# A change to a kernel

A Trainium2 kernel in raw Bass. Each change is traced through the code before it is run; then its result is given, and at the end why.

## The inputs

From the reference program:

~~~python
D_MODEL = 1024
BATCH = 1
SEQ = 256
DEPTH = 1
PLE_DIM = 256
HEAD_DIM = 64
A_Q_HEADS = 8
A_KV_HEADS = 2
A_GROUP = A_Q_HEADS // A_KV_HEADS
A_WINDOW = 128
B_HEADS = 8
B_PATTERNS = ((128, 1), (512, 4), (2048, 16))
N_HEADS_TOTAL = A_Q_HEADS + B_HEADS
A_Q = A_Q_HEADS * HEAD_DIM
A_KV = A_KV_HEADS * HEAD_DIM
B_W = B_HEADS * HEAD_DIM
D_IN = A_Q + 2 * A_KV + 3 * B_W
D_MIX = A_Q + B_W
D_FF = 2816
NUM_BUCKETS = 32
MAX_DISTANCE = 2048
BLOCK = 128
EPS = 1e-6
NEG_INF = -1e30
DEPTH_2 = 2
CTX_LEN = 256
GRID_W = 64
N_HEADS = 8
N_KV_HEADS = 2
KV_GROUP = N_HEADS // N_KV_HEADS
HEAD_DIM_2 = 128
ATTN_WIDTH = N_HEADS * HEAD_DIM_2
KV_WIDTH = N_KV_HEADS * HEAD_DIM_2
ROPE_AXIS_DIM = HEAD_DIM_2 // 2
ROPE_THETA = 10000.0
Q_BLOCK = 128
HYENA_WIDTH = D_MODEL // 2
HYENA_PROJ = 3 * HYENA_WIDTH
SHORT_CONV = 3
FILTER_EMB = 33
FILTER_BANDS = (FILTER_EMB - 1) // 2
FILTER_HIDDEN = 64
FILTER_OUT_GAIN = 0.05
DECAY_TARGET = 1e-2
FAST_DECAY_PCT = 0.3
SLOW_DECAY_PCT = 1.5
def setup_inputs(seed=0):
    out = dict(first_inputs(seed))
    for name, value in second_inputs(seed + 1).items():
        if name != "x":
            out[name + "_2"] = value
    return out
def setup_inputs(seed=0):
    import zlib
    import numpy as np
    out = dict(_drawn_inputs(seed))
    spreads = {}
    factors = {'sinks': 8.0,
     'ffn2_post_g': 3.675,
     'ple_pre_g': 4.846,
     'ctx_2': 3.844,
     'b_mod_2': 4.042,
     'q_norm_2': 8.0,
     'k_norm_2': 8.0,
     'conv_b_2': 8.0,
     'filt_freq_2': 3.848}
    for name, (base, spread) in spreads.items():
        noise = np.random.default_rng([zlib.crc32(name.encode()), seed]).standard_normal(out[name].shape)
        drawn = base * np.exp(spread * noise) if base else spread * noise
        out[name] = jnp.asarray(drawn.astype(out[name].dtype))
    for name, factor in factors.items():
        out[name] = (out[name] * factor).astype(out[name].dtype)
    return out
~~~

## The kernel

This version passes the check below. Parts that the changes do not touch are left out, as marked.

~~~python
from contextlib import ExitStack
import numpy as np
import concourse.bass as bass
from concourse import mybir
F32 = mybir.dt.float32
F32R = mybir.dt.float32r
ALU = mybir.AluOpType
ACT = mybir.ActivationFunctionType
AX = mybir.AxisListType
P = 128
D = 1024
KT = D // P
TX = 256
TB = 2 * TX
# ... lines 15 to 39 left out
def shape_tables():
# ... lines 41 to 57 left out
    col = np.tile(np.arange(64, dtype=np.float32), TX // 64)
    inv = (np.float32(10000.0) ** (-np.arange(0, 64, 2, dtype=np.float32) / np.float32(64))).astype(np.float32)
    ang = np.concatenate([row[:, None] * inv, col[:, None] * inv], axis=-1)
# ... lines 61 to 162 left out
def two_blocks_kernel(nc, d):
    with ExitStack() as ctx:
        sems = {}
        def S(name):
            if name not in sems:
                sems[name] = ctx.enter_context(nc.semaphore(name))
            return sems[name]
# ... lines 170 to 218 left out
        HSQ = at("HSQ", [P, 2, TB], 192 * K)
# ... lines 220 to 223 left out
        FW4 = [at("FW40", [FH, 2 * HW], A + 36 * K), at("FW41", [FH, 2 * HW], 120 * K)]
        DEC = [at("DEC0", [P, 2, HW], A + 32 * K), at("DEC1", [P, 2, HW], 124 * K)]
        HF = [at("HF0", [P, 2, 2, HW], A + 40 * K), at("HF1", [P, 2, 2, HW], 132 * K)]
        FWS = [at("FWS0", [FH, 2, HW], A + 44 * K), at("FWS1", [FH, 2, HW], 136 * K)]
        HBR = [at("HBR0", [1, HW], 138 * K), at("HBR1", [1, HW], 140 * K)]
        ZF = [at("ZF0", [FE, TX], A + 31 * K), at("ZF1", [FE, TX], 136 * K)]
        FW = [[at(f"FW{l}{i}", [FE if i == 0 else FH, FH], off + 256 * i) for i in range(3)] for l, off in enumerate((129 * K, 137 * K))]
        FU = [at("FU0", [FH, 4, TX], A + 24 * K), at("FU1", [FH, 4, TX], 132 * K)]
        HA = [at("HA0", [FH, 3, TX], A + 28 * K), at("HA1", [FH, 3, TX], 128 * K)]
        HY = at("HY", [P, 12, TB], A + 24 * K)
        YS = at("YS", [P, 2, CTILES, TX], A + 32 * K)
        VTT = [at("VTT0", [P, 2, HW], 128 * K), at("VTT1", [P, 2, HW], 140 * K)]
        UD = at("UD", [P, 2, 2, HT, P], A + 24 * K)
        A2HI, A2LO = at("A2HI", [P, KT, TB], A + 16 * K, F32R), at("A2LO", [P, KT, TB], A + 32 * K, F32R)
        MG = at("MG", [P, KT, TB], A)
        YF, OUTS = at("YF", [P, KT, TX], A + 16 * K), at("OUTS", [P, 2, D], A + 24 * K)
        GU = at("GU", [P, RING, 2, TX], 192 * K)
        SIL = at("SIL", [P, RING, TB], 192 * K)
        SG = at("SG", [P, 2, 2, TB], 192 * K)
# ... lines 243 to 250 stand in the diff
            t = at(name, shape, small[0])
            small[0] += (4 * int(np.prod(shape[1:])) + 31) // 32 * 32
            return t
        MOD = sm("MOD", [P, 2, 48, 2])
        GM = sm("GM", [P, 2, 2, 8, 2])
        HG = sm("HG", [P, 2, 8])
        SC = sm("SC", [P, 10 + 8 * 32])
        STD, RC = sm("STD", [P, 32]), sm("RC", [P, 32])
        NM, SMX, RS = sm("NM", [P, 2, 8]), sm("SMX", [P, 2, 8]), sm("RS", [P, 2, 8])
        SINK, SE = sm("SINK", [P, 2, 8]), sm("SE", [P, 2, 8])
        EPSC = sm("EPSC", [P, 2])
        UNUSED = sm("UNUSED", [P, 1])
        PS = ctx.enter_context(nc.psum_tensor("PS", [P, 8, 512], F32))
        bias_rows = nc.dram_tensor("bias_rows", (16, 384), F32).ap()
        spectrum_rows = nc.dram_tensor("spectrum_rows", (P, 8, TX), F32).ap()
        def par(name, first=0, n=1):
            g, row, rows = PAR_AT[name]
            return PAR[:, g, row + first:row + first + n]
        def over_tokens(ap, n):
# ... lines 270 to 297 left out
        def key_squares(layer):
            return HSQ[:, :, :].rearrange("p a (b n) -> p (a b) n", n=TX) if layer == 0 else HY[:, 2 * HT:3 * HT, TX:TB]
        def key_square(layer, kv, t):
            return key_squares(layer)[:, 2 * kv + t // 2, t % 2 * P:t % 2 * P + P]
        def key_root(layer):
            return HSQ[:, 0, 0:TX] if layer == 0 else HY[:, 0, TX:TB]
# ... lines 304 to 316 left out
        def rms_row(n_norm):
            return RT[:, 0:TX] if n_norm in COPIED else PS[:, ROW_BANK[n_norm], 0:TX]
        def grouped(n_norm, t):
            a = TX if n_norm in COPIED else 0
            return RT[:, a:a + 32 * t]
        def grouped_half(n_norm, v):
            a = TX if n_norm in COPIED else 64 * v
            return RT[:, a:a + 64]
# ... lines 325 to 345 left out
        def _(sp):
# ... lines 347 to 349 left out
                for t in range(2):
                    sp.dma_start(half(dst(RAW[:, c % RING, :]), t), half(src, t)).then_inc(S(f"raw{c % RING}"), 16)
            def cols(w, n_first, k=KT, width=2 * P):
                return w.rearrange("(k p) n -> p k n", p=P)[:, :, bass.ds(n_first, width)]
            def by_k(k):
                return lambda r: r.rearrange("p (k n) -> p k n", k=k)
            def mod_load(t):
                if mod_slot(t) >= 5 and mod_turns(t) == 1:
                    sp.wait_ge(S("pe_done"), FIRST["b1_out"])
                elif mod_slot(t) >= 3 and mod_turns(t) == 1:
                    sp.wait_ge(S("pe_done"), FIRST["b1_in"])
                    sp.wait_ge(S("bias_out"), 16)
                elif t == GU_MODS + 17:
                    sp.wait_ge(S("a_pv"), 4)
                if mod_before(t) is not None:
                    sp.wait_ge(S("mod_used"), mod_before(t) + 1)
                layer, r, k = t // MODC, t % MODC // 8, t % 8
                src = d["w_mod_2"][layer][P * k:P * k + P, 2048 * r:2048 * r + 2048]
                sp.dma_start(MRAW[mod_slot(t)][:, :, :], src.rearrange("p (b n) -> p b n", b=4)).then_inc(S(f"mod_raw{mod_slot(t)}"), 16)
            def half_load(h):
                if h == 0:
                    sp.wait_ge(S("y_h"), 4)
                    sp.wait_ge(S("h_ss"), 5)
                    sp.wait_ge(S("h_sum"), 5)
                elif h >= 5:
                    sp.wait_ge(S("mod_used"), MAIN + h - 4)
                k = h // 2
                src = d["w_mod_2"][1][P * k:P * k + P, 2048:4096].rearrange("p (b n) -> p b n", b=4)[:, :, TX * (h % 2):TX * (h % 2) + TX]
                sp.dma_start(MHALF[h % 5][:, :, :], src).then_inc(S(f"mod_raw{h % 5}"), 16)
            def late_load(n):
                if n == 0:
                    sp.wait_ge(S("pe_done"), FIRST["dn0"])
                elif n == 1:
                    sp.wait_ge(S("hs_lo"), 3 * (FT // 2))
                elif n == 5:
                    sp.wait_ge(S("h"), 3 * FT)
                    sp.wait_ge(S("late"), 160)
                elif n == 6:
                    sp.wait_ge(S("pe_done"), FIRST["dn0"])
                src = d["w_mod_2"][1][P * n:P * n + P, 4096:6144]
                sp.dma_start(MLATE[n][:, :, :], src.rearrange("p (b n) -> p b n", b=4)).then_inc(S(f"mod_raw{n}"), 16)
            def gate_up(stage, w, layer=None):
                view = w.rearrange("(k p) (t n) -> p k t n", p=P, t=2)
                def body(i, j, c):
                    if c == 1:
# ... lines 395 to 448 left out
            sp.dma_start(IDENT[:, :], d["ident"]).then_inc(S("in_x"), 16)
# ... lines 450 to 496 left out
        def _(pool):
# ... lines 498 to 529 left out
            def ctx_over_rms(inst):
                pool.wait_ge(S("n_rtc"), inst + 1)
                for k in range(KT):
                    pool.tensor_tensor(SQ2[:, k, TX:TB], X[:, k, TX:TB], RT[:, TX:TB], ALU.mult).then_inc(S("xrc"), 1)
# ... lines 534 to 573 left out
        def _(act):
# ... lines 575 to 609 left out
            def norm_std(n_norm, t):
                act.wait_ge(S("n_ss"), n_norm + 1)
                if n_norm in ROW_BANK:
                    act.activation(grouped(n_norm, t), PS[:, STAT_BANK[n_norm], 0:32 * t], ACT.Sqrt, scale=1.0 / D, bias=EPSC[:, 0:1])\
                       .then_inc(S("n_std"), 1)
                else:
                    act.activation(RT[:, 0:P * t], stat_row(n_norm, t), ACT.Sqrt, scale=1.0 / D, bias=EPSC[:, 0:1])\
                       .then_inc(S("n_std"), 1)
            def root_table():
                act.wait_ge(S("const"), 5)
                act.activation(UNUSED[:, :], EPSC[:, 0:1], ACT.Sqrt)
            def context_row(n_norm):
                act.wait_ge(S("n_bcc"), CTX_DONE[n_norm])
                act.activation(RT[:, TX:TB], PS[:, CTX_BANK[n_norm], 0:TX], ACT.Copy).then_inc(S("n_rtc"), 1)
            def squares(src, dst, ready, ks=range(KT)):
# ... lines 625 to 681 left out
            for inst, (pre, post) in enumerate(((0, 1), (4, 5))):
# ... lines 683 to 685 left out
                for ks in (range(6), range(6, KT)):
                    if ks[0]:
                        root_table()
                    squares(lambda k: acc(k, TX), lambda k: SQ1[:, k, :], lambda k: acc_ready(act, f + "_dn", inst, k, TX), ks)
# ... lines 690 to 713 left out
                for g in range(4):
                    s = g % 2
                    act.wait_ge(S("a_nm"), g + 1)
                    for b in range(8):
                        src = SB1[s][:, b, :] if b < 4 else SB0[s][:, b - 4, :]
                        act.activation(src, src, ACT.Exp, bias=NM[:, s, b:b + 1], accum_out=SMX[:, s, b:b + 1])\
# ... lines 720 to 732 left out
                for part in range(2):
                    for j in (range(3), range(3, 4))[part]:
                        split_w(None, FIRST["b1_out"] + j + AHEAD)
                    squares(lambda k: FB[:, k, :], lambda k: SQ1[:, k, :], lambda k: act.wait_ge(S("f_ev"), k // 2 + 1),
# ... lines 737 to 775 left out
            def modulated(n_norm, inst, which, shift, t, ready, squared=0):
                n = P * t
                squares(lambda k: X[:, k, 0:n], lambda k: SQ2[:, k, 0:n], ready, range(squared, KT))
                norm_std(n_norm, t)
                for k in range(KT):
# ... lines 781 to 783 left out
                    act.activation(AHI2[:, k, 0:TX], SQ2[:, k, 0:TX], ACT.Identity, bias=mod_tile(shift, k, 0))\
# ... lines 785 to 789 left out
            def ctx_modulated(inst, which, shift, ks=range(KT)):
                for k in ks:
                    act.wait_ge(S("xrc"), KT * inst + k + 1)
                    act.activation(SQ2[:, k, TX:TB], SQ2[:, k, TX:TB], ACT.Identity,
                                   scale=GM[:, layer, which, k, 1:2], bias=mod_tile(shift, k, 1)).then_inc(S("xmc"), 1)
                    if k > ks[0]:
                        ctx_hi(inst, k - 1)
                ctx_hi(inst, ks[-1])
            def ctx_hi(inst, k):
                act.wait_ge(S("xmc"), KT * inst + k + 1)
                act.activation(AHI2[:, k, TX:TB], SQ2[:, k, TX:TB], ACT.Copy).then_inc(S("ctx_hi"), 1)
            for layer in range(2):
                nt = TB if layer == 0 else TX
                y_done = 4 if layer == 0 else 6
                if layer == 0:
                    modulated(8, 0, 0, 0, 4, lambda k: (embedding_added(k), act.wait_ge(S("c_ev"), 4)))
                else:
                    root_table()
                    modulated(10, 2, 0, 0, 4, lambda k: act.wait_ge(S("xd"), 2 * (k + 1)))
# ... lines 809 to 815 stand in the diff
                    act.activation(q2, q2, ACT.Identity, scale=par("q_norm_2", layer)).then_inc(S("h_gain"), 1)
                def hyena_tiles(q, m0):
                    if layer == 0 and m0 < HT:
                        act.wait_ge(S("y_tr"), 2)
                    for t in range(2):
                        m = m0 + t
                        act.activation(HY[:, m, 0:nt], win_out(layer, q)[:, t, :], ACT.Identity,
                                       scale=par("conv_w_2", 36 * layer + 12 + m), bias=par("conv_b_2", 12 * layer + m))\
                           .then_inc(S("hy_mid"), 1)
                def turned_out(g):
                    act.wait_ge(S("y_tr"), sum(GROUPS[:layer]) + g + 1)
                    act.activation(VTT[g][:, :, :], PS[:, 4:6, :], ACT.Copy).then_inc(S("y_vt"), 1)
                def odd_part(y):
# ... lines 829 to 835 stand in the diff
                    act.wait_ge(S("y_h"), y_done)
                    for m in range(HT):
# ... lines 838 to 845 stand in the diff
                    grp, h = units[u]
                    s = u % 2
                    act.wait_ge(S("b_nm"), 2 * (u0 + u) + 2)
                    for t in range(2):
                        src = PS[:, 2 * s + t, :] if grp == 0 else PS[:, 2 * s, TX * t:TX * t + TX]
                        n = TB if grp == 0 else TX
                        col = h * tq + 2 * grp + t
                        act.activation(PB[:, s, t, 0:n], src, ACT.Exp, scale=RC[:, col:col + 1],
                                       bias=NM[:, s, t:t + 1], accum_out=SMX[:, s, t:t + 1]).then_inc(S("b_ex"), 1)
                for q, (kind, m0) in enumerate(WIN[layer]):
                    c = FIRST[f"win{layer}"] + q
                    split_w(None, c + AHEAD)
                    if layer == 0 and q == 0:
                        spectrum_out(0, 2)
                        spectrum_out(0, 3)
                    if q == 5 + layer:
                        for g in range(GROUPS[layer]):
                            turned_out(g)
                    if q == KEYS[layer] + 1:
                        key_roots()
                    if layer == 0 and 7 <= q <= 10:
                        odd_part(q - 7)
# ... lines 868 to 873 stand in the diff
                    act.wait_ge(S("pe_done"), c + 1)
                    if kind == "hy":
                        hyena_tiles(q, m0)
                    else:
                        act.activation(QKV[:, m0:m0 + 2, 0:win_n(layer, q)], win_out(layer, q), ACT.Copy).then_inc(S("qkv_ev"), 1)
                    if q == KEYS[layer]:
                        act.wait_ge(S("qkv_ev"), 6 * layer + 1)
                        act.activation(key_squares(layer), QKV[:, 8:10, :].rearrange("p a (b n) -> p (a b) n", n=TX), ACT.Square)\
                           .then_inc(S("h_sq"), 1)
                    if kind == "q":
                        query_pair(m0 // 2)
                    if layer == 1 and q == 0:
                        late_rows(MAIN + HALVES + 8, MROW2)
                    if layer == 1 and q in (1, 2):
                        ctx_modulated(2, 0, 0, range(4 * q - 4, 4 * q))
                for u, (grp, h) in enumerate(units):
                    if layer == 0 and u == len(units) - 2:
                        late_rows(MAIN + HALVES, MROW1)
                    if u and u + 1 < len(units):
# ... lines 893 to 948 left out
                squares(lambda k: X[:, k, 0:nt], lambda k: SQ2[:, k, 0:nt], updated, range(4))
# ... lines 950 to 973 left out
            squares(lambda k: X[:, k, 0:TX], lambda k: SQ1[:, k, :], lambda k: act.wait_ge(S("xd"), 2 * KT + k + 1))
            act.wait_ge(S("n_ss"), 13)
            act.activation(STD[:, 0:2], PS[:, 6, 0:2], ACT.Sqrt, scale=1.0 / D, bias=EPSC[:, 0:1]).then_inc(S("n_std"), 1)
            act.wait_ge(S("n_rt"), 13)
            act.wait_ge(S("out_tr"), 2)
            for a in range(2):
                act.activation(OUTS[:, 1, 512 * a:512 * a + 512], PS[:, OUT_BANK[1][a], :], ACT.Identity, scale=STD[:, 3:4])\
                   .then_inc(S("out_ev1"), 1)
        @block.vector
        def _(dve):
# ... lines 984 to 1001 left out
            def mod_sums(rows, layer, r):
                g, row, _ = PAR_AT["b_mod_2"]
                bias = PAR[:, g, row + 48 * layer:row + 48 * layer + 48].rearrange("p (r b c) -> p r b c", r=3, b=4)
                mods = MOD[:, layer, :, :].rearrange("p (r b c) v -> p r b c v", r=3, b=4)
                for v in range(2):
                    dve.tensor_tensor(mods[:, r, :, :, v], rows[:, :, :, 6 * layer + 2 * r + v], bias[:, r, :, :], ALU.add)\
# ... lines 1008 to 1016 left out
            def network(layer, l):
# ... lines 1018 to 1021 left out
                dve.tensor_scalar(FU[layer][:, 0, :], PS[0:FH, 7, 0:TX], PAR[0:FH, 3, row:row + 1], PAR[0:FH, 3, fr:fr + 1],
# ... lines 1023 to 1060 left out
            def norm_row(n_norm, t):
                dve.wait_ge(S("n_std"), n_norm + 1)
                if n_norm in ROW_BANK:
                    dve.reciprocal(grouped_half(n_norm, 0), grouped_half(n_norm, 0)).then_inc(S("n_rt"), 1)
                    if t == 4:
                        dve.reciprocal(grouped_half(n_norm, 1), grouped_half(n_norm, 1)).then_inc(S("n_rt2"), 1)
                    dve.wait_ge(S("n_bc"), ROWS_DONE[n_norm])
                    if n_norm in COPIED:
                        dve.tensor_copy(RT[:, 0:TX], PS[:, ROW_BANK[n_norm], 0:TX]).then_inc(S("n_copy"), 1)
                        dve.wait_ge(S("n_copy"), COPIED.index(n_norm) + 1)
                    return
                dve.reciprocal(RT[:, 0:P * t], RT[:, 0:P * t]).then_inc(S("n_rt"), 1)
# ... lines 1073 to 1089 left out
            dve.memset(ONES[:, :], 1.0).then_inc(S("const"), 1)
            dve.memset(EPSC[:, 0:1], EPS).then_inc(S("const"), 1)
            dve.memset(EPSC[:, 1:2], EPS * DH2).then_inc(S("const"), 1)
            for n, g in enumerate((0, 2)):
                dve.wait_ge(S("tr_par"), n + 1)
                dve.tensor_copy(PAR[:, g, 0:PAR_USED[g]], PS[:, 4 + n, 0:PAR_USED[g]]).then_inc(S("par_ev"), 1)
# ... lines 1096 to 1099 left out
            dve.wait_ge(S("hi_done"), 1)
            dve.tensor_tensor(WLO[:, 0, CH // 2:], RAW[:, 0, CH // 2:], WHI[:, 0, CH // 2:].bitcast(F32), ALU.subtract)\
               .then_inc(S("lo_done"), 1)
            gained_lo(0, "ffn1_pre_g", range(4, KT))
            split_w(None, 1)
            def later_parameters():
                dve.wait_ge(S("tr_par"), 3)
                for n, g in enumerate((1, 3)):
                    dve.tensor_copy(PAR[:, g, 0:PAR_USED[g]], PS[:, 7, n * P:n * P + PAR_USED[g]]).then_inc(S("par_ev"), 1)
            def embedding_rows():
                dve.wait_ge(S("tr_par"), 4)
                dve.tensor_copy(P32[:, :, :], PS[:, 6, :].rearrange("p (t n) -> p t n", t=2)).then_inc(S("p_ev"), 1)
                dve.wait_ge(S("in_bias"), 64)
                dve.wait_ge(S("tr_par"), 5)
                dve.tensor_tensor(EXT[:, :], PS[0:16, 7, 0:384], MASK[:, :], ALU.add).then_inc(S("ext_ev"), 1)
                dve.wait_ge(S("p_hi"), 1)
                dve.tensor_tensor(PLO[:, :, :], P32[:, :, :], PHI[:, :, :].bitcast(F32), ALU.subtract).then_inc(S("p_lo"), 1)
                dve.wait_ge(S("par_ev"), 4)
                dve.tensor_scalar(HG[:, 0, :], par("ffn1_post_g", 0, 8), 0.5, None, ALU.mult).then_inc(S("hg"), 1)
# ... lines 1119 to 1124 stand in the diff
                    dve.tensor_copy(X[:, 2 * b:2 * b + 2, TX:TB], PS[:, 6 + b % 2, :].rearrange("p (t n) -> p t n", t=2))\
                       .then_inc(S("c_ev"), 1)
            for inst, (pre, post) in enumerate(((0, 1), (4, 5))):
                f = f"ffn{inst + 1}"
                def both_parts(i, j):
                    dve.wait_ge(S("gu_lo"), lin(i, 3, FT * inst + j + 1))
                    dve.tensor_tensor(GU[:, j % RING, :, :], ringw(j)[:, :, 0:TX], GU[:, j % RING, :, :], ALU.add).then_inc(S("gu_sum"), 1)
                def hidden1(i, j, c):
                    if i is None and j == FT - 1:
                        first_hidden(inst, HB1, SHI1, SLO1, TX)
                    if i is None and j == 0:
                        split_w(i, c + AHEAD)
                    if i is not None or j != 1:
                        both_parts(i, j)
                    if i is None and j == 0:
                        split_w(i, c + AHEAD + 1)
                        both_parts(i, 1)
                        split_w(i, c + AHEAD + 2)
                        norm_row(pre, 2)
                    dve.wait_ge(S("gu_sum"), lin(i, 3, FT * inst + j + 1))
                    dve.tensor_tensor(GU[:, j % RING, :, :], GU[:, j % RING, :, :], over_tiles(RT[:, 0:TX], 2), ALU.mult)\
# ... lines 1146 to 1169 left out
                def z_tiles(i, j, c):
# ... lines 1171 to 1174 left out
                    dve.tensor_tensor(GU[:, j % RING, :, :], ring1(j), over_tiles(RT[:, 0:TX], 2), ALU.mult)\
# ... lines 1176 to 1178 left out
                    bias = PAR[:, g, bass.ds(lin(i, 6, row + 2 * j), 2)]
                    dve.tensor_tensor(Z[:, bass.ds(lin(i, 6, 2 * j), 2), :], GU[:, j % RING, :, :], over_tokens(bias, TX),
# ... lines 1181 to 1214 left out
                def normalise(g):
# ... lines 1216 to 1221 left out
                    dve.reciprocal(RS[:, s, :], SMX[:, s, :]).then_inc(S("a_rs"), 1)
# ... lines 1223 to 1255 left out
            for j in range(4):
# ... lines 1257 to 1266 left out
                dve.tensor_tensor(GU[:, j % RING, :, :], ringp(j), over_tiles(RT[:, 0:TX], 2), ALU.mult).then_inc(S("pg"), 1)
# ... lines 1268 to 1285 left out
                        dve.wait_ge(S("mod_used"), MAIN + HALVES + (1 if k == 0 else 8))
                    dve.wait_ge(S("act_hi"), KT * a_inst + k + 1)
                    dve.scalar_tensor_tensor(out=ALO2[:, k, 0:TX], in0=SQ2[:, k, 0:TX], scalar=MOD[:, layer, shift + k, 0:1],
                                             in1=AHI2[:, k, 0:TX].bitcast(F32), op0=ALU.add, op1=ALU.subtract)\
                       .then_inc(S("act_lo"), 1)
                for k in range(KT):
                    dve.scalar_tensor_tensor(out=SQ2[:, k, 0:TX], in0=X[:, k, 0:TX], scalar=GM[:, layer, which, k, 0:1],
                                             in1=rms_row(n_norm), op0=ALU.mult, op1=ALU.mult).then_inc(S("xm"), 1)
                    if k >= 2:
                        low(k - 2)
                low(KT - 2)
                low(KT - 1)
                if halves == 2 and layer == 0:
                    ctx_low(inst)
            def ctx_low(inst, ks=range(KT)):
                for k in ks:
                    dve.wait_ge(S("ctx_hi"), KT * inst + k + 1)
                    dve.tensor_tensor(ALO2[:, k, TX:TB], SQ2[:, k, TX:TB], AHI2[:, k, TX:TB].bitcast(F32), ALU.subtract)\
                       .then_inc(S("ctx_lo"), 1)
            for layer in range(2):
# ... lines 1306 to 1312 stand in the diff
                    for kv in range(2):
                        dve.scalar_tensor_tensor(out=QKV[:, 8 + kv, :], in0=QKV[:, 8 + kv, :], scalar=par("k_norm_2", layer),
                                                 in1=key_bank(layer, kv), op0=ALU.mult, op1=ALU.mult).then_inc(S("h_kn"), 1)
                def rotated(r):
                    tile = (8, 0, 2, 4, 6)[r]
                    if r == 0:
                        dve.wait_ge(S("h_kn"), 2 * layer + 2)
                    else:
                        dve.wait_ge(S("h_gain"), 4 * layer + r)
                        dve.wait_ge(S("h_sum"), 5 * layer + r)
                    dve.stream_shuffle(BR[:, :, :], QKV[:, tile:tile + 2, 0:TX], SWAP).then_inc(S("h_rot"), 1)
                    dve.wait_ge(S("h_rot"), 5 * layer + r + 1)
                    dve.tensor_tensor(BR[:, :, :], BR[:, :, :], over_tiles(ROPE[:, 1, :], 2), ALU.mult).then_inc(S("h_sin"), 1)
                    dve.wait_ge(S("h_sin"), 5 * layer + r + 1)
                    dve.wait_ge(S("h_cos"), 5 * layer + r + 1)
                    dve.tensor_tensor(QKV[:, tile:tile + 2, 0:TX], QKV[:, tile:tile + 2, 0:TX], BR[:, :, :], ALU.add)\
                       .then_inc(S("h_sum"), 1)
                def tapped(q, m0):
                    n = HY_TURN[layer][q]
                    dve.wait_ge(S("hy_mid"), 12 * layer + 2 * n + 2)
# ... lines 1333 to 1362 left out
                    dve.tensor_tensor(YT1[:, :, :], re, KIZ[:, h, :, :], ALU.mult).then_inc(S("y_mul"), 1)
                    dve.tensor_tensor(YT2[:, :, :], im, KR[:, h, :, :], ALU.mult).then_inc(S("y_mul"), 1)
                    dve.wait_ge(S("y_mul"), 6 * y + 5)
                    dve.tensor_tensor(YS[:, h, 2:4, :], YT1[:, :, :], YT2[:, :, :], ALU.add).then_inc(S("y_mul"), 1)
                def convolved(y):
                    h, g0 = y % 2, TX * (y // 2)
                    y += 4 * layer
                    even = PS[:, 6, 0:TX].rearrange("p (m n) -> p m n", m=2)
                    out = HY[:, 8 + 2 * h:10 + 2 * h, g0:g0 + TX]
                    dve.wait_ge(S("y_odd"), y + 1)
                    dve.tensor_tensor(out[:, :, 0:P], even, ODD[:, :, :], ALU.add).then_inc(S("y_sum"), 1)
                    dve.tensor_tensor(out[:, :, P:TX][:, :, ::-1], even, ODD[:, :, :], ALU.subtract)\
                       .then_inc(S("y_sum"), 1)
                    dve.wait_ge(S("y_sum"), 2 * y + 2)
                    dve.tensor_tensor(out, out, HY[:, 2 * h:2 * h + 2, g0:g0 + TX], ALU.mult).then_inc(S("y_h"), 1)
                def gated_lo():
                    for m in range(HT):
                        dve.wait_ge(S("hh_hi"), HT * layer + m + 1)
                        dve.tensor_tensor(HLO[:, m, 0:nt], HY[:, 8 + m, 0:nt], HHI[:, m, 0:nt].bitcast(F32), ALU.subtract)\
# ... lines 1382 to 1390 stand in the diff
                    grp, h = units[u]
                    s = u % 2
                    dve.wait_ge(S("b_s"), u0 + u + 1)
                    src = PS[:, 2 * s:2 * s + 2, :] if grp == 0 else PS[:, 2 * s, :].rearrange("p (t n) -> p t n", t=2)
                    dve.tensor_reduce(NM[:, s, 2:4], src, AX.X, ALU.max, negate=True).then_inc(S("b_nm"), 1)
                    dve.wait_ge(S("b_nm"), 2 * (u0 + u) + 1)
                    col = h * tq + 2 * grp
                    dve.tensor_tensor(NM[:, s, 0:2], NM[:, s, 2:4], RC[:, col:col + 2], ALU.mult).then_inc(S("b_nm"), 1)
                def normalise2(u):
                    s = u % 2
                    n = TB if units[u][0] == 0 else TX
                    dve.wait_ge(S("b_ex"), 2 * (u0 + u) + 2)
                    dve.reciprocal(RS[:, s, 0:2], SMX[:, s, 0:2]).then_inc(S("b_rs"), 1)
                    dve.wait_ge(S("b_rs"), u0 + u + 1)
                    for t in range(2):
                        dve.tensor_scalar(PB[:, s, t, 0:n], PB[:, s, t, 0:n], RS[:, s, t:t + 1], None, ALU.mult)\
                           .then_inc(S("b_p"), 1)
                def attended(u):
                    grp, h = units[u]
# ... lines 1410 to 1563 left out
            dve.reciprocal(STD[:, 2:4], STD[:, 0:2]).then_inc(S("n_rt"), 1)
            dve.wait_ge(S("n_rt"), 13)
            dve.wait_ge(S("out_tr"), 2)
            for a in range(2):
                dve.tensor_scalar(OUTS[:, 0, 512 * a:512 * a + 512], PS[:, OUT_BANK[0][a], :], STD[:, 2:3], None, ALU.mult)\
                   .then_inc(S("out_ev0"), 1)
        @block.tensor
        def _(pe):
# ... lines 1572 to 1673 left out
            def turned_out(ks):
                for k in ks:
                    pe.wait_ge(S("n_sq"), KT * 12 + k + 1)
                    for t in range(2):
                        last = pe.matmul(PS[:, 6, t:t + 1], SQ1[:, k, t * P:t * P + P], ONES[:, 0:1],
# ... lines 1679 to 1684 left out
                    for t in range(2):
                        last = pe.transpose(PS[:, OUT_BANK[t][k // 4], k % 4 * P:k % 4 * P + P], YF[:, k, t * P:t * P + P], IDENT[:, :])
                    if k % 4 == 3:
                        last.then_inc(S("out_tr"), 1)
            def spare(bank, count):
                for _ in range(count):
                    pe.matmul(PS[:, bank, 0:TX], IDENT[:, :], ONES[:, :].unsqueeze(1).broadcast_to([P, 2, P]), start=True, stop=True)
            def mod_turn(turn=1, bank=5, rows=MROW):
                pe.wait_ge(S("mod_row"), turn)
                for q in range(4):
                    last = pe.transpose(PS[:, bank, q * P:q * P + P], rows[:, q * P:q * P + P], IDENT[:, :])
# ... lines 1696 to 1725 left out
            def norm_sums(n_norm, t, src, ks=range(KT)):
                for k in ks:
                    pe.wait_ge(S("n_sq"), KT * n_norm + k + 1)
                    v = t // 2
                    for g in range(4):
                        tokens = src[:, k, 0:P * t].rearrange("p (v g n) -> p g v n", v=v, g=4)[:, g, :, :]
                        out = PS[32 * g:32 * g + 32, STAT_BANK[n_norm], 0:64 * v].rearrange("p (v n) -> p v n", v=v)
                        last = pe.matmul(out, ONES[:, 0:32], tokens, start=k == 0, stop=k == KT - 1)
                    if k == KT - 1:
                        last.then_inc(S("n_ss"), 1)
            def norm_rows(n_norm):
                for v in range(n_stat(n_norm) // 2):
# ... lines 1738 to 1742 left out
                    for g in range(4):
                        last = pe.matmul(PS[:, bank, 64 * g:64 * g + 64], IDENT[:, 32 * g:32 * g + 1].broadcast_to([P, P]),
                                         grouped_half(n_norm, v), start=True, stop=True)
                    last.then_inc(S("n_bcc" if v else "n_bc"), 1)
            def norm_sum_added(count, n_norm):
                pe.wait_ge(S("n_pre"), 3 * count + 3)
                pe.matmul(stat_row(n_norm, 2), ONES[:, :], SQ1[:, 0, :], start=True, stop=True).then_inc(S("n_ss"), 1)
# ... lines 1750 to 1752 left out
            for b in range(4):
                for k in (2 * b, 2 * b + 1):
                    for t in range(2):
                        last = pe.transpose(PS[:, b, k % 2 * TX + t * P:k % 2 * TX + t * P + P], XS[:, t, k * P:k * P + P], IDENT[:, :])
                last.then_inc(S("tr_x"), 1)
            for n, g in enumerate((0, 2)):
                rows = PAR_USED[g]
                pe.wait_ge(S(f"in_par{g}"), 16 * sum(at[0] == g for at in PAR_AT.values()))
                pe.transpose(PS[:, 4 + n, 0:rows], GS[0:rows, g, :], IDENT[0:rows, 0:rows]).then_inc(S("tr_par"), 1)
            pe.wait_ge(S("const"), 5)
            def later_parameters():
                for n, g in enumerate((1, 3)):
                    rows = PAR_USED[g]
                    pe.wait_ge(S(f"in_par{g}"), 16 * sum(at[0] == g for at in PAR_AT.values()))
                    last = pe.transpose(PS[:, 7, n * P:n * P + rows], GS[0:rows, g, :], IDENT[0:rows, 0:rows])
                last.then_inc(S("tr_par"), 1)
            def embedding_rows():
                pe.wait_ge(S("in_p"), 16)
                pe.wait_ge(S("n_std"), 1)
                for k in range(2):
                    for t in range(2):
                        last = pe.transpose(PS[:, 6, k * TX + t * P:k * TX + t * P + P], PST[:, t, k * P:k * P + P], IDENT[:, :])
# ... lines 1775 to 1778 left out
            def context(part):
# ... lines 1780 to 1785 left out
                for b in range(2 * part, 2 * part + 2):
                    for k in (2 * b, 2 * b + 1):
                        for t in range(2):
                            last = pe.transpose(PS[:, 6 + b % 2, k % 2 * TX + t * P:k % 2 * TX + t * P + P], CS[:, t, k * P:k * P + P],
                                                IDENT[:, :])
                    last.then_inc(S("tr_c"), 1)
            for inst, (pre, post) in enumerate(((0, 1), (4, 5))):
# ... lines 1793 to 1859 left out
                def keys_first(g):
# ... lines 1861 to 1867 left out
                    for hl in range(4):
                        for a, src in enumerate((SB0[s][:, hl, :], SB1[s][:, hl, 0:P], SB1[s][:, hl, P:TX])):
                            bank, col = (3 * hl + a) // 4 + 3, (3 * hl + a) % 4 * P
                            last = pe.transpose(PS[:, bank, col:col + P], src, IDENT[:, :])
# ... lines 1872 to 1889 left out
                for b in range(3):
                    for a in range(4 * b, min(4 * b + 4, 10)):
                        tile = 5 if a < 2 else 13 + a // 2
                        last = pe.transpose(PS[:, 3 + b, a % 4 * P:a % 4 * P + P], Z[:, tile, a % 2 * P:a % 2 * P + P], IDENT[:, :])
# ... lines 1894 to 1977 left out
            for layer in range(2):
# ... lines 1979 to 1995 left out
                tq = nt // P
                def key_sums():
                    pe.wait_ge(S("h_sq"), 5 * layer + 1)
                    pe.wait_ge(S("hy_taps"), 24 * layer + 16)
                    for kv in range(2):
                        for t in range(4):
                            last = pe.matmul(PS[32 * t:32 * t + 32, 7, kv * P:kv * P + P], ONES[:, 0:32], key_square(layer, kv, t),
                                             start=True, stop=True)
                    last.then_inc(S("h_ss"), 1)
                def key_rows():
                    pe.wait_ge(S("h_kr"), layer + 1)
                    if layer == 1:
                        pe.wait_ge(S("y_mul"), 36)
                    for kv in range(2):
                        for t in range(4):
                            last = pe.matmul(key_bank(layer, kv)[:, t * P:t * P + P], IDENT[:, 32 * t:32 * t + 1].broadcast_to([P, P]),
                                             key_root(layer)[:, kv * P:kv * P + P], start=True, stop=True)
                    last.then_inc(S("h_krow"), 1)
                def query_sums(pair):
# ... lines 2015 to 2023 stand in the diff
                    if g:
                        pe.wait_ge(S("y_vt"), sum(GROUPS[:layer]) + g)
                    for r in range(2):
                        for m in range(HT):
                            last = pe.transpose(PS[:, 4 + r, m * P:m * P + P], mirrored(layer, g, r)[:, m, :], IDENT[:, :])
                    last.then_inc(S("y_tr"), 1)
                def forward(y):
                    h, g = y % 2, y // 2
                    if y == 0:
                        pe.wait_ge(S("y_vt"), sum(GROUPS[:layer + 1]))
                        pe.wait_ge(S("tables"), (48, 128)[layer])
                    else:
                        pe.wait_ge(S("y_mul"), 6 * (y + 4 * layer - 1) + 5)
                    for ct in range(CTILES):
                        last = pe.matmul(PS[:, 4 + ct // 2, ct % 2 * TX:ct % 2 * TX + TX], FOLD[:, ct * P:ct * P + P],
                                         VTT[g][:, ct // 2, TX * h:TX * h + TX], start=True, stop=True)
                    last.then_inc(S("y_fwd"), 1)
                def inverse(y):
                    h = y % 2
# ... lines 2043 to 2082 left out
                    for a, kt in enumerate(kts):
                        last = pe.matmul(PS[:, 6 + u % 2, 0:TX], VT2[:, 2 * kt + h // 4, :], PT2[:, u % 2, a, :],
                                         start=a == 0, stop=a == len(kts) - 1)
                    last.then_inc(S("b_pv"), 1)
                def within(q):
                    if layer == 0:
                        if q == 5:
                            turned(1)
                            key_sums()
                        elif q == 6:
                            key_rows()
                        elif 7 <= q <= 10:
                            inverse(q - 7)
                    else:
                        if q == 6:
                            forward(0)
                        elif q == 7:
                            key_sums()
                        elif q == 8:
# ... lines 2102 to 2107 stand in the diff
                        scores2(0)
                def behind(q):
                    if layer == 0 and q == 4:
                        turned(0)
                    if layer == 0 and 5 <= q <= 8:
                        forward(q - 5)
                    if layer == 1 and q == 2:
                        mod_turn(3, 1, MROW2)
                    if layer == 1 and q == 5:
                        turned(0)
                    if layer == 1 and q == 6:
                        forward(1)
                    if layer == 1 and q == 8:
                        inverse(1)
                for q, (kind, m0) in enumerate(WIN[layer]):
                    c, n = FIRST[f"win{layer}"] + q, win_n(layer, q)
                    out = win_out(layer, q)
                    outs = [out[:, 0, :], out[:, 1, :]]
                    if layer == 0 and q == 1:
                        pe.wait_ge(S("s_ev"), 4)
                    if 4 <= q <= 10:
                        bank_free(pe, layer, q)
                    if q == 11:
                        pe.wait_ge(S("y_mul"), (24, 36)[layer])
                        pe.wait_ge(S("h_kn"), 2 * layer + 2)
                    if layer == 1 and q == KEYS[1]:
                        pe.wait_ge(S("ctx_lo"), 3 * KT)
                        pe.wait_ge(S("mod_ev"), 12)
                    if q == 0 and layer == 0:
                        by_halves(c, outs, AHI2, ALO2, ("act_lo", 5 * KT), ("ctx_lo", 0))
                    elif q == 0:
                        by_columns(None, c, outs, AHI2, ALO2, n, ready=wait_k("act_lo", KT * (5 + 2 * layer)))
                    else:
                        by_columns(None, c, outs, AHI2, ALO2, n, between=lambda last: within(q))
# ... lines 2142 to 2148 stand in the diff
                    last.then_inc(S("v_tr"), 1)
                def hyena_tiles(j, ts):
                    c = FIRST[f"oh{layer}"] + j
                    for t in ts:
                        for k in range(HT):
                            last = product(PS[:, 4 * j + t, 0:nt], *weights(c, t, k, 4 * P), HHI[:, k, 0:nt], HLO[:, k, 0:nt],
                                           k == 0, k == HT - 1)
                    return last
                scores2(1)
                for u, (grp, h) in enumerate(units):
                    late = layer == 0 and NH2 - 1 <= u < 2 * NH2 - 1
                    last_two = u - len(units) + 2
                    if u and u + 1 < len(units):
                        scores2(u + 1)
                    if late:
                        half_modulation(2 * (u - NH2 + 1))
                        half_modulation(2 * (u - NH2 + 1) + 1)
                    if u:
                        values(u - 1)
# ... lines 2168 to 2170 left out
                    for a in range(4 if grp == 0 else 2):
                        for t in range(2):
                            last = pe.transpose(PS[:, 4 + a // 2, a % 2 * TX + t * P:a % 2 * TX + t * P + P],
                                                PB[:, u % 2, t, a * P:a * P + P], IDENT[:, :])
# ... lines 2175 to 2280 left out
~~~

## The check

Each version is built for the chip and then run in the instruction-level simulator with its race detector on. The run must end, and the outputs must be finite and agree with the reference within bounds. A version can fail by a data race, a semaphore race, a deadlock, NaN or inf, wrong values, a read of memory that it has not written, or a refusal by the build. The simulator fills memory that was never written with NaN and refuses most reads of bytes that still belong to an earlier tile.

## Change 1, to the kernel above

~~~diff
--- before.py
+++ after.py
@@ -243,8 +243,10 @@
         YT1, YT2 = at("YT1", [P, 2, TX], 120 * K), at("YT2", [P, 2, TX], 122 * K)
         P32 = at("P32", [P, 2, TX], 198 * K)
         RT = at("RT", [P, TB], 200 * K)
+        QROOT = RT[:, TX:TX + P]
         ODD = at("ODD", [P, 2, P], 200 * K)
         PAR = at("PAR", [P, 4, P], 202 * K)
+        SEL = PAR[:, 3, 32:71]
         IDENT, ONES = at("IDENT", [P, P], 204 * K), at("ONES", [P, P], 204 * K + 512)
         small = [205 * K]
         def sm(name, shape):
@@ -809,7 +811,7 @@
                 def query_pair(pair):
                     if pair == 0 and layer == 0:
                         act.wait_ge(S("h_kn"), 2)
-                    act.wait_ge(S("h_ss"), 5 * layer + pair + 1)
+                    act.wait_ge(S("h_ss"), 6 * layer + pair + 1)
                     act.wait_ge(S("qkv_ev"), 6 * layer + pair + 2)
                     q2 = QKV[:, 2 * pair:2 * pair + 2, 0:nt]
                     act.activation(HSQ[:, :, 0:nt], q2, ACT.Square).then_inc(S("h_sq"), 1)
@@ -829,7 +831,7 @@
                     act.wait_ge(S("y_inv"), 4 * layer + y + 1)
                     act.activation(ODD[:, :, :], PS[:, 6, TX:TB].rearrange("p (m n) -> p m n", m=2), ACT.Copy).then_inc(S("y_odd"), 1)
                 def key_roots():
-                    act.wait_ge(S("h_ss"), 5 * layer + 1)
+                    act.wait_ge(S("h_ss"), 6 * layer + 1)
                     act.activation(key_root(layer), PS[:, 7, 0:TX], ACT.Sqrt, scale=1.0 / DH2, bias=EPSC[:, 0:1])\
                        .then_inc(S("h_std"), 1)
                 def gated_hi():
@@ -838,8 +840,12 @@
                         act.activation(HHI[:, m, 0:nt], HY[:, 8 + m, 0:nt], ACT.Copy).then_inc(S("hh_hi"), 1)
                 tq = nt // P
                 def query_roots():
-                    act.wait_ge(S("h_ss"), 5 * layer + 5)
-                    act.activation(STD[:, 0:8 * tq], PS[:, 7, TX:TX + 8 * tq], ACT.Sqrt, bias=EPSC[:, 1:2]).then_inc(S("h_std"), 1)
+                    act.wait_ge(S("h_ss"), 6 * layer + 6)
+                    act.activation(STD[:, 0:2 * tq], PS[:, 7, TX:TX + 2 * tq], ACT.Sqrt, bias=EPSC[:, 1:2]).then_inc(S("h_std"), 1)
+                def early_roots():
+                    act.wait_ge(S("h_ss"), 6 * layer + 4)
+                    act.activation(QROOT[0:32 * tq, :], PS[0:32 * tq, 7, TX:TX + P], ACT.Sqrt, bias=EPSC[0:32 * tq, 1:2])\
+                       .then_inc(S("h_std"), 1)
                 units = [(0, h) for h in range(NH2)] + ([(1, h) for h in range(NH2)] if layer == 0 else [])
                 u0 = 2 * NH2 * layer
                 def exps(u):
@@ -868,6 +874,7 @@
                     if layer == 1 and q in (8, 9):
                         odd_part(q - 8)
                     if q == 11:
+                        early_roots()
                         gated_hi()
                         query_roots()
                         exps(0)
@@ -1119,6 +1126,9 @@
                 dve.tensor_scalar(HG[:, 1, :], par("ffn2_post_g", 0, 8), 0.5, None, ALU.mult).then_inc(S("hg"), 1)
                 dve.wait_ge(S("in_bias"), 64)
                 dve.tensor_scalar(SINK[:, 1, :], SINK[:, 0, :], -1.0, None, ALU.mult).then_inc(S("hg"), 1)
+                dve.memset(SEL[:, 0:7], 0.0)
+                dve.memset(SEL[:, 7:8], 1.0)
+                dve.memset(SEL[:, 8:39], 0.0)
             def context(part):
                 for b in range(2 * part, 2 * part + 2):
                     dve.wait_ge(S("tr_c"), b + 1)
@@ -1306,7 +1316,7 @@
                 nt = TB if layer == 0 else TX
                 modulated(8 + 2 * layer, 2 * layer, 5 + 2 * layer, 0, 0, 4)
                 def key_roots():
-                    dve.wait_ge(S("h_std"), 2 * layer + 1)
+                    dve.wait_ge(S("h_std"), 3 * layer + 1)
                     dve.reciprocal(key_root(layer), key_root(layer)).then_inc(S("h_kr"), 1)
                 def keys():
                     dve.wait_ge(S("h_krow"), layer + 1)
@@ -1382,9 +1392,12 @@
                            .then_inc(S("hh_lo"), 1)
                 tq = nt // P
                 def query_roots():
-                    dve.wait_ge(S("h_std"), 2 * layer + 2)
-                    dve.reciprocal(RC[:, 0:8 * tq], STD[:, 0:8 * tq]).then_inc(S("h_rc"), 1)
-                    dve.wait_ge(S("h_rc"), layer + 1)
+                    dve.wait_ge(S("h_std"), 3 * layer + 3)
+                    dve.reciprocal(RC[:, 0:6 * tq].rearrange("p (h t) -> p h t", t=tq),
+                                   PS[:, 7, TX + P:TX + P + 32 * tq].rearrange("p (t h) -> p h t", t=tq)[:, 0:6, :])\
+                       .then_inc(S("h_rc"), 1)
+                    dve.reciprocal(RC[:, 6 * tq:8 * tq], STD[:, 0:2 * tq]).then_inc(S("h_rc"), 1)
+                    dve.wait_ge(S("h_rc"), 2 * layer + 2)
                 units = [(0, h) for h in range(NH2)] + ([(1, h) for h in range(NH2)] if layer == 0 else [])
                 u0 = 2 * NH2 * layer
                 def maxima(u):
@@ -2015,9 +2028,18 @@
                     pe.wait_ge(S("h_sq"), 5 * layer + pair + 2)
                     for h in (2 * pair, 2 * pair + 1):
                         for t in range(tq):
-                            last = pe.matmul(PS[:, 7, TX + h * tq + t:TX + h * tq + t + 1], HSQ[:, h % 2, t * P:t * P + P], ONES[:, 0:1],
-                                             start=True, stop=True)
+                            squares = HSQ[:, h % 2, t * P:t * P + P]
+                            if pair < 3:
+                                last = pe.matmul(PS[32 * t:32 * t + 32, 7, TX:TX + P], SEL[:, 7 - h:39 - h], squares,
+                                                 start=h == 0, stop=h == 5)
+                            else:
+                                col = TX + (h - 6) * tq + t
+                                last = pe.matmul(PS[:, 7, col:col + 1], squares, ONES[:, 0:1], start=True, stop=True)
                     last.then_inc(S("h_ss"), 1)
+                def roots_turned():
+                    pe.wait_ge(S("h_std"), 3 * layer + 2)
+                    pe.transpose(PS[:, 7, TX + P:TX + P + 32 * tq], QROOT[0:32 * tq, :], IDENT[0:32 * tq, 0:32 * tq])\
+                      .then_inc(S("h_ss"), 1)
                 def turned(g):
                     ud0 = 2 * sum(GROUPS[:layer])
                     pe.wait_ge(S("y_ud"), ud0 + 2 * g + 2)
@@ -2102,6 +2124,8 @@
                             inverse(0)
                         elif q == 9:
                             key_rows()
+                    if q == 11:
+                        roots_turned()
                     if 8 <= q <= 11:
                         query_sums(q - 8)
                     if q == 11:
@@ -2142,7 +2166,7 @@
                     behind(q)
                 def values_turned():
                     pe.wait_ge(S("y_sum"), (8, 12)[layer])
-                    pe.wait_ge(S("h_std"), 2 * layer + 2)
+                    pe.wait_ge(S("h_rc"), 2 * layer + 2)
                     for a in range(8):
                         last = pe.transpose(PS[:, 6 + a // 4, a % 4 * P:a % 4 * P + P], QKV[:, 10 + a % 2, a // 2 * P:a // 2 * P + P],
                                             IDENT[:, :])
~~~

### Trace

1. The diff, in order.
 - Names: `QROOT` = `RT[:, TX:TX+P]` (201 K to 201.5 K); `SEL` = `PAR[:, 3, 32:71]` (39 columns).
 - ACT `query_pair`, `key_roots`: the `h_ss` base goes from 5 to 6 per layer.
 - ACT `query_roots`: waits for 6·layer+6 and reads 2·tq columns. New `early_roots`: waits for 6·layer+4, reads PSUM bank 7, writes `QROOT`, increments `h_std`.
 - ACT at q == 11: `early_roots()` comes first.
 - DVE: three memsets of `SEL`; `key_roots` uses base 3 of `h_std`; `query_roots` has two reciprocals, with `h_rc` two per layer.
 - PE: `query_sums` for pairs 0 to 2 accumulates rows in bank 7; new `roots_turned` at q == 11; `values_turned` waits on `h_rc`.

2. `h_ss` values. Layer 0 on PE: `key_sums` gives 1, q = 8, 9, 10 give pairs 0, 1, 2 (2, 3, 4), `roots_turned` at q = 11 gives 5, pair 3 gives 6. Layer 1 gives 7 to 12. ACT waits: pair 0 on 1, pair 3 on 4 (pair 2 has read `HSQ`), `early_roots` on 4, `query_roots` on 6. In layer 1 these become 7, 10, 10, 12. All match.

3. `h_std` values: key 1, early 2, query 3; then 4, 5, 6. DVE key waits are 3·layer+1, PE `roots_turned` waits for 3·layer+2, and DVE query waits for 3·layer+3. Does this form a cycle? `early_roots` needs pair 2, issued at PE q = 10. On ACT it stands before `act.wait_ge(S("pe_done"), c + 1)` of q = 11, so PE can proceed from window 11. `query_roots` needs pair 3, whose waits are `h_sq` 5 and, through program order, `h_std` 2. `gated_hi` between them waits for `y_h` 4, which comes from `convolved(3)` after `inverse(3)` at q = 10. No cycle in the printed lines.

4. Selector arithmetic. For head h the stationary operand is `SEL[:, 7-h:39-h]`; the one at column 7 falls at output row h. h = 0 uses columns 7 to 38, h = 2 uses 5 to 36, h = 5 uses 2 to 33. So row 32t+h receives the sum for head h, and the other rows gain zero. Rows 6 to 31 are written with zero, hence readable and finite under `Sqrt` with the bias.

5. Accumulation group. `start=h == 0` clears the bits of bank 7 in quadrant t. Does another start hit bank 7 before h == 5? In layer 0, `key_sums` is at q = 5 and `key_rows` at q = 6. In layer 1, `key_sums` is at q = 7 and `key_rows` at q = 9, inside the group; its target is `key_bank`, defined in left-out lines. Its wait `S("y_mul"), 36` points to the forward banks 4 and 5. `inverse` is consumed from bank 6, and `forward` and `turned` use 4 and 5. Window banks are not printed. No printed line breaks the group. By the Trainium skill's page on PSUM, a later start clears bits, not data, so pair 3 starting in the bank after h == 5 keeps the transposed columns.

6. Bank 7 sharing. ACT reads TX..TX+P in `early_roots`; PE next writes there only after `h_std` 2. The transpose writes TX+P to TX+P+32tq: 384 to 512 for tq = 4, which fits. Pair 3 writes 256 to 263. ACT reads these at `h_ss` 6, and DVE reads bank 7 after `h_std` 3, so ACT has finished. `values_turned` waits for both reciprocals (`h_rc` 2, then 4). In layer 1, pair 0 of the sums waits for `h_sq` 7, which ACT issues after its `key_roots` read. Closed.

7. Mapping. Transposed column 32t+h, viewed "p (t h) -> p h t" and cut to 6 heads, lands in `RC` at h·tq+t. Pair 3 lands at 6·tq+(h-6)·tq+t. Both equal the old `h * tq + t`. Values use the same bias, then reciprocal. The transpose input is [32tq, 128] with an identity of [32tq, 32tq]; legal for 128 and for 64. Output quadrants start at 32t, and fp32 PSUM reads by DVE are allowed.

8. `QROOT` bytes. `ODD` covers 200 K to 201 K, `QROOT` begins at 201 K. In layer 1 the context row in `RT[:, TX:TB]` is read by Pool, and ACT waits for all `xrc` by q = 2 in `ctx_modulated`, long before q = 11. Buffers in left-out lines at 201 K cannot be checked.

9. `SEL` bytes. The memsets carry no increment. Later DVE increments stand behind them on the same queue; the Trainium skill calls this queue strict FIFO, and PE waits on such increments much later (`h_kr` in `key_rows`, for one). Do they overwrite parameters? That needs `PAR_USED[3]` above 32; the value is left out. The memsets stand after the `par_ev` 4 wait, so the copy does not overwrite them.

10. Unchanged users of the renumbered counters. SP's `half_load(0)` still has:
 `sp.wait_ge(S("y_h"), 4)`, `sp.wait_ge(S("h_ss"), 5)`, `sp.wait_ge(S("h_sum"), 5)`.
 Before, `h_ss` 5 was the last query sum of layer 0. Now 5 is `roots_turned`, and pair 3's eight matmuls reading `HSQ` complete only at 6. What does the wait guard? The DMA writes SBUF `MHALF`; the SBUF operands of layer 0's sum matmuls behind `h_ss` are `HSQ` (192 K to 196 K) and constants. So its evident purpose is to free `HSQ` for one of the five 4 KiB half buffers. The addresses of `MHALF` are left out.

11. Do the other two waits cover pair 3? `y_h` 4 comes from `convolved(3)` and must precede `query_roots`, since ACT's `gated_hi` waits for it. `h_sum` 5 comes from `rotated(4)`, which waits for `h_gain` 4, `h_sum` 4 and `h_cos` 5. `h_gain` 4 is ACT's scaling of `QKV` and does not depend on PE's pair 3 sums. Nothing printed links either to `h_ss` 6, unless DVE calls `rotated(4)` after its `query_roots`, a placement in left-out lines. Pair 3 is issued by PE right behind the transpose that raises 5, so the load can be released while these reads are unordered.

12. Weighing. Counts, mapping, accumulation and PSUM handoffs close. The one stale consumer is `half_load`: its threshold now precedes the final read of `HSQ`. The likely first failure is the race detector reporting the half-row DMA write against pair 3's reads. It would pass if `MHALF` avoids 192 K to 196 K or if an unseen wait orders the load; otherwise a data race is expected.

Verdict before the run: it fails with a data race (chance of passing: 42 in 100).

### Result

The version failed with a data race.

~~~text
RaceCondition: Single-core race (core 0)
WRITE(MHALF2_101) without proper synchronization with prior op READ(HSQ_121) which is PE instruction #4543, but this WRITE is only synchronized with PE instructions through #4542. The current op is SDMA packets on HWDGE queue of SP (qSPDynamicHW) engines 0,1,2,3,4,5,6,7,8,9,10,11,12,13,14,15 (#251 on engine 0).
Prior Instruction I-10300 :  PE Matmult wait:S[h_sq]>=5 out=[dt.float32@PS_set+3840:[[4096, 128], [1, 1]]] in=[dt.float32@ONES_168_set:[[128, 128], [1, 1]], dt.float32@HSQ_121_set:[[1024, 128], [1, 128]]] start_tensor_calc=True stop_tensor_calc=True tile_size=(128, 128) tile_position=(0, 0) 
Current Instruction I-645 :  SP DMACopy out=[dt.float32@MHALF2_101_set:[[1024, 128], [256, 4], [1, 256]]] in=[dt.float32@in_w_mod_2_dram_set+7079936:[[6144, 128], [512, 4], [1, 256]]] queue=qSPDynamicHW mode=Copy oob_is_err=True cce_op=AluOpType.bypass single_packet=False ant_dge_precooked=True  update:S[mod_raw2]+=16
  F
~~~

## Trying a fix

Steps 10 and 11 found this. `READ(HSQ_121)`, PE #4543, is pair 3's first matmul (PS+3840 is bank 7, column 256). The `MHALF2` write is ordered only through #4542, likely the transpose that raises `h_ss` to 5. `half_load` needs 6; the message is cut.

~~~diff
--- before.py
+++ after.py
@@ -372,5 +372,5 @@
                 if h == 0:
                     sp.wait_ge(S("y_h"), 4)
-                    sp.wait_ge(S("h_ss"), 5)
+                    sp.wait_ge(S("h_ss"), 6)
                     sp.wait_ge(S("h_sum"), 5)
                 elif h >= 5:
~~~

Count 6 is raised by the last pair 3 matmul, so every layer 0 read of `HSQ` precedes the half loads. No deadlock is expected: pair 3 needs only `h_sq` 5 and the transpose already awaited. The remaining risk is a fault hidden behind the first, such as a left-out user of `h_std` or `h_rc`, or a start in bank 7 inside the layer 1 accumulation group. Nothing printed shows one. Chance of passing: 87 in 100.

The patched version passed the check.

The pass confirms that waiting for 6 closes the reported race and that no second fault shows in the simulator; the patched version was not run on a chip. The patch cures the fault. It restores the order that 5 gave before the renumbering, keeps the whole change and gives up only a release ahead of pair 3's reads, which was the fault. No other stale `h_ss` waiter is printed.

## Why change 1 failed

The deciding rule comes from the code: a wait that alone frees a buffer must ask for a count that is reached only after the buffer's last read. Before the change, the increment after layer 0's pair 3 was count 5, so the same line was right. A chip is exposed too: the Trainium skill's architecture page says that engines synchronize only through semaphores, so the DMA may replace squares before they are summed. Actual corruption there is not run.

The trace in hindsight. Step 10 decided it by checking an unchanged waiter against the renumbered `h_ss`; step 11 tested the other two waits. Both hold. Step 10 inferred the `MHALF` overlap from the wait, since the addresses are left out; the message confirms it for `MHALF2`. The source offset 7079936 = 1024·6144 + 128·6144 + 2048 gives h = 2, so the reported write is the third half load, which inherits the h == 0 wait. Step 11's doubt about unseen ordering is settled as well: `y_h` 4 and `h_sum` 5 did not cover the matmul. Steps 5, 8 and 9 left open `key_bank` and the window banks, other users of 201 K, and `PAR_USED[3]`. The patched version keeps all of those, so its pass settles them for the simulator only.

To carry over. When a change inserts an increment into a counted semaphore, list every waiter on every queue, including DMA issuers outside the diff. For each, check that its threshold still falls after the last access it guards, or that another wait orders that access.
